# A change to a kernel

A Trainium2 kernel in raw Bass. Each change is traced through the code before it is run; then its result is given, and at the end why.

## The inputs

From the reference program:

~~~python
D_MODEL = 1024
BATCH = 1
SEQ = 1024
DEPTH = 2
CHUNK = 64
HEAD_DIM = 64
N_MIXERS = 2
SWA_Q_HEADS = 16
SWA_KV_HEADS = 4
SWA_WINDOW = 128
SWA_WIN_CHUNKS = SWA_WINDOW // CHUNK
FOX_HEADS = 16
FOX_QBLOCK = 128
D_FF = -(-8 * D_MODEL // (3 * 256)) * 256
ROPE_THETA = 10000.0
RMS_EPS = 1e-6
NEG_INF = -1e30
N_A_LAYERS = (DEPTH + 1) // 2
N_B_LAYERS = DEPTH // 2
kernel_name = "hybrid_swa_sink_fox_trunk"
_drawn_inputs = setup_inputs
def setup_inputs(seed: int = 0) -> dict:
    key = jax.random.key(seed)
    ks = jax.random.split(key, 16)
    f32 = jnp.float32
    D = D_MODEL
    swa_in_w = (SWA_Q_HEADS + 2 * SWA_KV_HEADS) * HEAD_DIM
    fox_in_w = 3 * FOX_HEADS * HEAD_DIM + FOX_HEADS
    x = jax.random.normal(ks[0], (BATCH, SEQ, D), f32)
    norm_mix = 1.0 + 0.05 * jax.random.normal(ks[1], (DEPTH, D), f32)
    norm_ffn = 1.0 + 0.05 * jax.random.normal(ks[2], (DEPTH, D), f32)
    swa_w_in = jax.random.normal(ks[3], (N_A_LAYERS, D, swa_in_w), f32) * D ** -0.5
    swa_sinks = jax.random.normal(ks[4], (N_A_LAYERS, SWA_Q_HEADS), f32)
    swa_w_out = jax.random.normal(ks[5], (N_A_LAYERS, SWA_Q_HEADS * HEAD_DIM, D), f32) * (SWA_Q_HEADS * HEAD_DIM) ** -0.5
    fox_w_in = jax.random.normal(ks[6], (N_B_LAYERS, D, fox_in_w), f32) * D ** -0.5
    fox_f_bias = (jnp.linspace(1.0, 6.0, FOX_HEADS, dtype=f32)[None, :]
                  + 0.1 * jax.random.normal(ks[7], (N_B_LAYERS, FOX_HEADS), f32))
    fox_w_out = jax.random.normal(ks[8], (N_B_LAYERS, FOX_HEADS * HEAD_DIM, D), f32) * (FOX_HEADS * HEAD_DIM) ** -0.5
    ffn_w_gate_up = jax.random.normal(ks[9], (DEPTH, D, 2 * D_FF), f32) * D ** -0.5
    ffn_w_down = jax.random.normal(ks[10], (DEPTH, D_FF, D), f32) * D_FF ** -0.5
    norm_final = 1.0 + 0.05 * jax.random.normal(ks[11], (D,), f32)
    return {"x": x, "norm_mix": norm_mix, "norm_ffn": norm_ffn,
            "swa_w_in": swa_w_in, "swa_sinks": swa_sinks, "swa_w_out": swa_w_out,
            "fox_w_in": fox_w_in, "fox_f_bias": fox_f_bias, "fox_w_out": fox_w_out,
            "ffn_w_gate_up": ffn_w_gate_up, "ffn_w_down": ffn_w_down,
            "norm_final": norm_final}
def setup_inputs(seed=0):
    import zlib
    import numpy as np
    out = dict(_drawn_inputs(seed))
    spreads = {}
    factors = {'swa_sinks': 8.0}
    for name, (base, spread) in spreads.items():
        noise = np.random.default_rng([zlib.crc32(name.encode()), seed]).standard_normal(out[name].shape)
        drawn = base * np.exp(spread * noise) if base else spread * noise
        out[name] = __import__('jax').numpy.asarray(drawn.astype(out[name].dtype))
    for name, factor in factors.items():
        out[name] = (out[name] * factor).astype(out[name].dtype)
    return out
~~~

## The kernel

This version passes the check below. Parts that the changes do not touch are left out, as marked.

~~~python
import numpy as np
from contextlib import ExitStack
import concourse.bass as bass
from concourse import mybir
FP32 = mybir.dt.float32
F32R = mybir.dt.float32r
BF16 = mybir.dt.bfloat16
ALU = mybir.AluOpType
ACT = mybir.ActivationFunctionType
AX = mybir.AxisListType
P = 128
SEQ = 1024
D = 1024
KD = D // P
TT = SEQ // P
HALF = SEQ // 2
HD = 64
CHUNK = 64
SWA_Q, SWA_KV = 16, 4
GQ = SWA_Q // SWA_KV
FOX_H = 16
D_FF = 2816
FT = D_FF // P
DG = 2
DSTEPS = 7 * DG
DP = 4 * DSTEPS
D_REST = FT - KD * DG
# ... lines 28 to 34 stand in the diff
def trunk(nc, x, norm_mix, norm_ffn, swa_w_in, swa_sinks, swa_w_out, fox_w_in, fox_f_bias, fox_w_out,
          w_gate_up, w_down, norm_final, rope, masks, out):
    ctx = ExitStack()
    with ctx:
        base = (nc.sbuf_base + 63) // 64 * 64
        def at(name, kib, shape, dt=FP32):
            return nc.alloc_sbuf_tensor_at(name, shape, dt, offset=base + int(kib * 1024))
        x_t = at("x_t", 0, [P, KD, SEQ])
        fox_p = [[at(f"fox_p{e}{g}", (6 * e, 12 + 8 * e)[g], [P, (6, TT)[g], 2 * P]) for g in range(2)] for e in range(2)]
        swa_p = [at(f"swa_p{i}", 32 + 2 * i, [P, HALF]) for i in range(2)]
        h_hi = at("h_hi", 32, [P, KD, SEQ], F32R)
        h_lo = at("h_lo", 64, [P, KD, SEQ], F32R)
        x_fin = at("x_fin", 32, [P, KD, SEQ])
        score = [at(f"score{i}", (32, 36, 40, 44, 88, 92)[i], [P, SEQ]) for i in range(6)]
        swa_score = [at(f"swa_score{i}", 40 + 2 * i, [P, HALF]) for i in range(4)]
        swa_own = [at(f"swa_own{i}", (136, 48)[i], [P, TT, P]) for i in range(2)]
        swa_crossed = [at(f"swa_crossed{i}", 52 + 4 * i, [P, TT, P]) for i in range(2)]
        fox_loads = [[[at(f"fox_{w}{e}_{n}", k, [P, SEQ], F32R) for w, k in zip(("q_hi", "q_lo", "k"), ks)]
                      for e, ks in enumerate(heads)] + [at(f"fox_v_{n}", kv, [P, TT, P]) if kv else None]
# ... lines 54 to 74 left out
        work_c = at("work_c", 180, [P, SEQ])
# ... lines 76 to 124 left out
        f_bias = small("f_bias", [FOX_H, 1])
        nat_v = small("nat_v", [P, TT])
        nat_y = small("nat_y", [P, TT])
        nat_t = small("nat_t", [P, TT])
        neg_max = [small(f"neg_max{i}", [P, GQ]) for i in range(6)]
        psum_l = [small(f"psum_l{i}", [P, GQ]) for i in range(6)]
        sink_e = [small(f"sink_e{i}", [P, GQ]) for i in range(4)]
        inv_l = [small(f"inv_l{i}", [P, GQ]) for i in range(6)]
        eps_c = small("eps_c", [P, 1])
# ... lines 134 to 139 stand in the diff
        wf_both = at("wf_both", 184 + 0.5, [P, KD, 3 * FOX_H], F32R)
        wf_hi, wf_lo = wf_both[:, :, 0:FOX_H], wf_both[:, :, 2 * FOX_H:3 * FOX_H]
        causal = at("causal", 192, [P, P])
        psum = nc.alloc_psum_tensor("psum", [P, 8 * HALF], FP32)
        bank = [psum[:, i * HALF:(i + 1) * HALF] for i in range(8)]
        x_scr = nc.dram_tensor("x_scr", [P, KD, SEQ], FP32).ap()
        fox_qk = [nc.dram_tensor(f"fox_qk_{w}", [2 * FOX_H * HD, SEQ], FP32).ap() for w in ("hi", "lo")]
        fox_v = nc.dram_tensor("fox_v", [FOX_H // 2 * P, TT, P], FP32).ap()
        hid_scr = nc.dram_tensor("hid_scr", [P, FT, SEQ], FP32).ap()
        t_scr = nc.dram_tensor("t_scr", [P, KH * DG, 4 * HALF], FP32).ap()
        cum_scr = nc.dram_tensor("cum_scr", [FOX_H, SEQ], FP32).ap()
        def sem(name):
            return ctx.enter_context(nc.semaphore(name))
# ... lines 153 to 155 left out
        mm_done = sem("mm_done")
        evac_done = sem("evac_done")
# ... lines 158 to 163 left out
        xin_loaded = [sem(f"xin_loaded{i}") for i in range(TT)]
# ... lines 165 to 168 left out
        h_ready = sem("h_ready")
# ... lines 170 to 177 left out
        rstd_ready = sem("rstd_ready")
        swapped = sem("swapped")
        cos_done = sem("cos_done")
        sin_done = sem("sin_done")
        c_ready = sem("c_ready")
        part_high = sem("part_high")
# ... lines 184 to 189 stand in the diff
        gate_mm = sem("gate_mm")
        gate_v = sem("gate_v")
        gate_a = sem("gate_a")
        gate_stored = sem("gate_stored")
# ... lines 194 to 227 left out
        x_stored = sem("x_stored")
# ... lines 229 to 233 left out
        C_O0 = C_A0 + SWA_IN
        C_F0 = C_O0 + 2 * KD
        C_A1 = C_F0 + KD
        C_O1 = C_A1 + FOX_IN
        C_F1 = C_O1 + 2 * KD
        C_END = C_F1 + KD
        def wait(eng, s, value):
            if not (isinstance(value, int) and value <= 0):
                eng.wait_ge(s, value)
# ... lines 243 to 268 left out
        def a_block(q, i):
            if i in S_OF:
                return a_sum[S_OF[i]][:, :, :]
            strip, k0 = {0: (0, 0), 1: (0, KH), 6: (1, KH)}[i]
# ... lines 273 to 293 left out
        def out_bank(t):
            b = (0, 2, 6)[t % 3]
            return psum[:, b * HALF:b * HALF + D]
        def half(h):
            return slice(h * HALF, (h + 1) * HALF)
        def apart(eng):
            eng.nop(nofuse=True)
        block = ctx.enter_context(nc.Block())
        class Attention:
# ... lines 303 to 315 stand in the diff
                self.p_act, self.p_dve = sem(f"{name}_p_act"), sem(f"{name}_p_dve")
                self.pv_done = sem(f"{name}_pv_done")
                self.oh_done = sem(f"{name}_oh_done")
                self.o_free = sem(f"{name}_o_free")
                self.tiles = [(0, 1), (2, 3), (4,), (5,), (6,), (7,)] if self.fox else [(t,) for t in range(TT)]
# ... lines 321 to 324 left out
                self.blocks = [[[(0, 0, 1), (1, 0, 2)]], [[(2, 0, 3)], [(3, 0, 4)]]] + \
                    [[[(t, 0, 4)], [(t, 4, t - 3)]] for t in range(4, TT)] if self.fox else [[0]] * TT
                self.fills = [len(b) for b in self.blocks]
                self.unit_fills = sum(self.fills)
                self.groups = TT // 2 if self.fox else TT
# ... lines 330 to 353 left out
        swa, fox = Attention("swa"), Attention("fox")
# ... lines 355 to 410 left out
        w_in_view = {"swa": swa_w_in[0].rearrange("(k p) n -> p k n", p=P),
# ... lines 412 to 419 left out
        def _(sp):
            def load_w(c, p, src, n=KD, into=w_raw):
                wait(sp, w_split, c - 1)
                sp.dma_start(into[p][:, 0:n, :], src).then_inc(w_loaded[p], 16)
            def strip(view, m):
                return view[:, :, bass.ds(m * P, P)]
            def load_out_w(c0, view, j):
                load_w(c0 + j, j % 2, strip(view, j % KD))
            def load_out(c0, view, layer):
                sp.wait_ge(mm_done, 2 * (c0 + 1))
# ... lines 430 to 433 left out
            def load_heads(a, u, b):
                wait(sp, a.max_done, 2 * a.steps * (u - 1))
                for e in range(2):
                    q_hi, q_lo, k = fox_operands(u, b)[e]
                    for r in range(2):
                        sp.dma_start(q_hi[rows(r), :].bitcast(FP32), fox_qk[0][bass.ds((2 * u + e) * HD, HD), :])\
                            .then_inc(a.qk_in[b], 16)
                        sp.dma_start(k[rows(r), :].bitcast(FP32), fox_qk[r][bass.ds((FOX_H + 2 * u + e) * HD, HD), :])\
                            .then_inc(a.qk_in[b], 16)
                        sp.dma_start(q_lo[rows(r), :].bitcast(FP32), fox_qk[1][bass.ds((2 * u + e) * HD, HD), :])\
                            .then_inc(a.qk_in[b], 16)
            def load_cum(a, u):
                for e in range(2):
                    wait(sp, a.max_done, a.count(u - 1, e, a.steps - 1) + 1)
                    sp.dma_start(fox_cum(u, e)[:, :], cum_scr[bass.ds(2 * u + e, 1), :].to_broadcast([P, SEQ]))\
                        .then_inc(cum_in[e], 16)
            def load_v(a, u, b):
                wait(sp, a.pv_done, a.groups * (u - 1))
                sp.dma_start(fox_v_of(b)[:, :, :], fox_v[bass.ds(u * P, P), :, :]).then_inc(a.v_in[b], 16)
            def swap_halves(c):
                sp.wait_ge(evac_done, 2 * c + 2)
                wait(sp, c_ready, c)
# ... lines 456 to 462 left out
            def cross_values(i):
                sp.wait_ge(value_high, 2 * (i + 1))
                sp.dma_start(swa_crossed[i][rows(0), 1:TT, :], swa_own[i][rows(0), 1:TT, :]).then_inc(v_crossed[i], 16)
                sp.dma_start(swa_crossed[i][rows(1), 1:TT, :], swa_own[i][rows(1), 0:TT - 1, :]).then_inc(v_crossed[i], 16)
            def load_pair(a, u, b):
                load_heads(a, u, b)
                load_v(a, u, b)
                load_cum(a, u)
            def load_a(layer, j, q):
                r = FT * layer + j
                wait(sp, a_low, NP * (r - 1))
                sp.dma_start(a_raw[q][:, 0, :, :], strip(gu_view[layer], j)).then_inc(a_loaded[q], 16)
                sp.dma_start(a_raw[q][:, 1, :, :], strip(gu_view[layer], FT + j)).then_inc(a_loaded[q], 16)
            def store_hid(layer, j, q):
                sp.wait_ge(hid_done, 2 * (FT * layer + j + 1))
                sp.dma_start(hid_scr[:, bass.ds(j, 1), :], hid_out[q][:, :].unsqueeze(1)).then_inc(hid_stored[q], 16)
# ... lines 479 to 498 left out
            def load_down(layer, c0, stored_x):
# ... lines 500 to 530 left out
                sp.wait_ge(x_stored, stored_x)
# ... lines 532 to 565 left out
                        load_d(0)
                        load_d(1)
                        load_set(3)
                sp.wait_ge(d_prod, base + 48)
                load_set(4)
# ... lines 571 to 589 stand in the diff
                else:
                    for i in range(2):
                        cross_values(i)
                k = 2 if a.fox else 0
                for j in range(2, 4):
                    load_out_w(C_O1 if a.fox else C_O0, w_out_view[a.name], j)
# ... lines 596 to 605 left out
            for t in range(TT):
# ... lines 607 to 617 left out
            for r in range(2):
                sp.dma_start(sinks[rows(r), :], swa_sinks.rearrange("a (n r) -> r a n", r=2)[r].to_broadcast([HD, SWA_Q // 2]),
                             allow_slow_non_contiguous=True).then_inc(const_in, 16)
            load_w(2, 0, strip(w_in_view["swa"], 2))
            for c in range(SWA_IN - SWA_V):
                if c + 3 < SWA_IN:
                    load_w(c + 3, (c + 3) % 2, strip(w_in_view["swa"], c + 3))
# ... lines 625 to 627 left out
            sp.wait_ge(x_stored, 16)
            for j in range(2):
                load_out_w(C_O0, w_out_view["swa"], j)
            attention_loads(swa)
            load_out(C_O0, w_out_view["swa"], 0)
            load_ffn(0, C_F0, 16 * (KD + 1))
            for p in range(2):
                load_w(C_A1 + p, p, strip(w_in_view["fox"], p), into=dw_raw)
            sp.wait_ge(w_split, C_A1 + 2)
# ... lines 637 to 647 stand in the diff
            for t in range(0, TT, 2):
                sp.wait_ge(out_ready[0], t // 2 + 1)
                sp.dma_start(out_view[t], out_tile[t][:, :]).then_inc(out_stored[0], 16)
            for p in range(2):
                sp.wait_ge(out_stored[p], 16 * TT // 2)
        @block.gpsimd
        def _(pool):
# ... lines 655 to 682 left out
            def weight_sums(r, q):
# ... lines 684 to 686 left out
                for n, (dst, in0, in1, op) in enumerate(((0, a10, a11, ALU.add), (1, a00, a10, ALU.subtract),
                                                         (2, a_sum[0][:, :, :], a00, ALU.subtract),
                                                         (3, a01, a_sum[2][:, :, :], ALU.subtract))):
                    wait(pool, a_low, NP * (r - 1) + 3 + n)
                    wait(pool, a_summed, 4 * r + n)
# ... lines 692 to 728 left out
            def sum_squares_out(g):
                used = SQ_USED[g]
                for j in range(2 * KD):
# ... lines 732 to 735 left out
                    wait(pool, sq_used, used)
# ... lines 737 to 757 left out
            def rope_cosine(c):
                pool.wait_ge(evac_done, 2 * c + 2)
                wait(pool, c_ready, c)
# ... lines 761 to 785 left out
        def _(act):
            def high(c, p):
                if isinstance(c, int) and c < SWA_IN:
                    act.wait_ge(w_scaled, c + 1)
                else:
                    act.wait_ge(w_loaded[p], 8 * (c - p) + 16)
                wait(act, mm_done, 2 * c - 2)
                nc.scalar.activation(w_hi[p][:, :, :], w_raw[p][:, :, :], ACT.Copy).then_inc(w_high, 1)
            def d_high(c, p, n=D_REST):
                act.wait_ge(w_loaded[p], 8 * (c - p) + 16)
                wait(act, mm_done, 2 * c - 2)
                nc.scalar.activation(dw_hi[p][:, 0:n, :], dw_raw[p][:, 0:n, :], ACT.Copy).then_inc(w_high, 1)
            def norm_root(k, part=None):
                if k == 0:
                    act.wait_ge(start_sum, TT)
# ... lines 801 to 803 left out
                nc.scalar.activation(nat_y[:, c], norm_ssq(k)[:, c], ACT.Sqrt, bias=eps_c[:, :], scale=1.0 / D)\
                    .then_inc(sd_done, 1)
            def norm_spread(k, part=None):
                rstd = rstd_ffn if k % 2 else rstd_lin
                for h in range(2) if part is None else (part,):
                    act.wait_ge(bc_done, 2 * k + h + 1)
                    nc.scalar.activation(rstd[:, half(h)], bank[6 + h], ACT.Copy).then_inc(rstd_ready, 1)
            def part_high_of(p, before, scale, s, value):
                act.wait_ge(s, value)
                wait(act, stored[p], 16 * (before - p))
                nc.scalar.activation(part_hi[p][:, :], work_c[:, :], ACT.Copy, scale=scale).then_inc(part_high, 1)
            def value_copy(p, n, into, before=None):
                if before is not None:
                    act.wait_ge(stored[p], before)
                for h in range(2):
                    act.wait_ge(part_t, 2 * n + h + 1)
                    nc.scalar.activation(into[p][:, half(h)], bank[4 + h], ACT.Copy).then_inc(value_high, 1)
            def store_part(p, before, dst, m):
# ... lines 822 to 831 stand in the diff
                act.wait_ge(a.max_done, n + 1)
                if a.fox:
                    for i, t in enumerate(a.tiles[s]):
                        sc = score[sl][:, fox_at(t):fox_at(t) + fox_w(t)]
                        last = nc.scalar.activation(sc, sc, ACT.Exp, bias=neg_max[sl][:, i:i + 1], scale=-1.0,
# ... lines 837 to 839 left out
                for b in range(4):
                    at0 = slice(b * P, (b + 1) * P)
                    nc.scalar.activation(swa_score[sl][:, at0], bank[s % 4][:, at0], ACT.Exp,
                                         bias=neg_max[sl][:, b:b + 1], scale=-SCALE,
                                         accum_out=psum_l[sl][:, b:b + 1] if b < 1 else None)
                nc.scalar.activation(sink_e[sl][:, :], sink_e[sl][:, :], ACT.Exp).then_inc(a.exp_done, 1)
            def probs_high(a, u, e, s):
# ... lines 847 to 850 left out
                wait(act, a.pv_done, a.groups * u + g - 1)
# ... lines 852 to 858 left out
                else:
                    nc.scalar.activation(swa_p[par][:, :], tb, ACT.Copy).then_inc(a.p_act, 1)
            def result_high(a, u, e, s):
                g = a.group(s)
                act.wait_ge(a.pv_done, a.groups * u + g + 1)
                if a.fox:
                    apart(act)
                    nc.scalar.activation(o_hi[g // 2][:, bass.ds(u, 1), g % 2 * 2 * P:(g % 2 + 1) * 2 * P],
                                         bank[O_BANK][:, 0:2 * P].unsqueeze(1), ACT.Copy).then_inc(a.oh_done, 1)
                else:
                    nc.scalar.activation(swa_out(o_hi, u, s), swa_result(), ACT.Copy).then_inc(a.oh_done, 1)
# ... lines 870 to 893 left out
            def update_out(c0, g, layer):
                k, r0 = g + 1, FT * layer
                for j in range(2 * KD):
# ... lines 897 to 899 left out
                    act.wait_ge(evac_done, 2 * (c0 + j) + 2)
# ... lines 901 to 905 left out
                    if h:
                        act.dma_start(x_scr[:, m, :], x_t[:, m, :]).then_inc(x_stored, 16)
# ... lines 908 to 917 left out
            def update_ffn(c0, k, c_next=None):
                def pair(i, ahead):
                    for p in range(2):
                        c, m = c0 + 2 * i + p, 2 * i + p
                        for h in range(2):
                            act.wait_ge(evac_done, 2 * c + h + 1)
                            apart(act)
                            dst = (h_hi if c_next else x_fin)[:, bass.ds(m, 1), half(h)]
                            nc.scalar.activation(dst, x_t[:, bass.ds(m, 1), half(h)], ACT.Copy,
                                                 scale=gains[:, k + 1, bass.ds(m, 1)]).then_inc(hi_done, 1)
                            squares(m, k, h)
                        if c_next:
                            act.dma_start(x_scr[:, bass.ds(m, 1), :], x_t[:, bass.ds(m, 1), :]).then_inc(x_stored, 16)
# ... lines 931 to 937 left out
            def weight_high(r, q, i):
# ... lines 939 to 942 left out
                wait(act, *prod_at(r - 1, i))
                nc.scalar.activation(a_hi[i][:, :, :], a_block(q, i), ACT.Copy).then_inc(a_high, 1)
            def block_high(layer, i):
# ... lines 946 to 950 left out
                nc.scalar.activation(b_hi[i][:, :, :], src[:, :, :], ACT.Copy).then_inc(b_high, 1)
            def set_part_high(layer, k):
                act.wait_ge(set_in[k], 16 * (layer + 1))
                nc.scalar.activation(set_hi[k][:, :], set_full[k][:, :], ACT.Copy).then_inc(set_high, 1)
            def down_weight_high(layer, c):
# ... lines 956 to 966 left out
                nc.scalar.activation(a_hi[c % NP][:, :, :], d_operand(g, i, w), ACT.Copy).then_inc(d_ahigh, 1)
            def down_block_high(layer, n):
                act.wait_ge(d_block_in[n % 4], d_loads(layer, n))
                nc.scalar.activation(b_hi[D_SLOT[n]][:, :, :], d_full[D_SLOT[n]][:, :, :], ACT.Copy).then_inc(d_bhigh, 1)
# ... lines 971 to 981 left out
            def products_act(r, q, first=False, last=False, layer=0, c0=0):
                bk = lambda i: prod_bank(q, i)
                act.wait_ge(*prod_at(r, 0))
                wait(act, c_done, 4 * r - 3)
                nc.scalar.activation(p1_keep[:, :], bk(0), ACT.Copy).then_inc(p1_kept, 1)
# ... lines 987 to 992 left out
                wait(act, p57_kept, r)
                nc.scalar.activation(p5_keep[:, :], bk(2), ACT.Copy).then_inc(p5_kept, 1)
# ... lines 995 to 1003 left out
                wait(act, c_done, 4 * r)
                nc.scalar.activation(u2_keep[:, :], bk(4), ACT.Copy).then_inc(u2_kept, 1)
# ... lines 1006 to 1036 left out
            for t in range(TT):
                ps, here = start_ps(t), (slice(None), slice(None), slice(t * P, (t + 1) * P))
                act.wait_ge(xin_t, t + 1)
                nc.scalar.activation(h_hi[here], ps, ACT.Copy)
                nc.scalar.activation(x_t[here], ps, ACT.Copy).then_inc(start_copy, 1)
# ... lines 1042 to 1044 left out
            act.wait_ge(start_copy, TT)
            act.dma_start(x_scr[:, :, :], x_t[:, :, :]).then_inc(x_stored, 16)
# ... lines 1047 to 1056 left out
            act.wait_ge(x_stored, 16)
# ... lines 1058 to 1064 left out
            nc.scalar.activation(wf_hi, wf_raw[:, :, :], ACT.Copy).then_inc(gate_w, 1)
            def fox_in_pair(i, scale, first=False):
                for p in range(2):
                    m = 2 * i + p
                    c = C_A1 + m
                    high(c + 2, p)
                    if not (first and p == 0):
                        store_part(1 - p, m - 1, fox_qk, m - 1)
                    part_high_of(p, m, scale, evac_done, 2 * c + 2)
            fox_in_pair(0, -1.0, True)
            act.wait_ge(gate_v, 6)
            nc.scalar.activation(gate[3][:, :], gate[2][:, :], ACT.Exp).then_inc(gate_a, 1)
            act.wait_ge(gate_v, 7)
            nc.scalar.activation(gate[5][:, :], gate[4][:, :], ACT.Ln).then_inc(gate_a, 1)
            with act.Fori(1, 4) as i:
# ... lines 1080 to 1102 stand in the diff
            update_ffn(C_F1, 3)
            norm_root(4)
            act.wait_ge(newton, NEWTON_STEPS * 7)
            for t in range(1, TT, 2):
                act.wait_ge(out_t, t + 1)
                nc.scalar.activation(out_tile[t][:, :], out_bank(t), ACT.Copy, scale=nat_y[:, t:t + 1])\
# ... lines 1109 to 1112 left out
        def _(dve):
            V = nc.vector
            def low(c, p):
                dve.wait_ge(w_high, c + 1)
                V.tensor_tensor(w_lo[p][:, :, :], w_raw[p][:, :, :], w_hi[p][:, :, :].bitcast(FP32), ALU.subtract)\
                    .then_inc(w_split, 1)
# ... lines 1119 to 1138 left out
            def norm_diag(k, part=None):
# ... lines 1140 to 1142 left out
                V.tensor_tensor(diag[:, c, :], ident[:, :].unsqueeze(1).to_broadcast([P, n, P]),
                                nat_y[:, c].unsqueeze(2).to_broadcast([P, n, P]), ALU.mult).then_inc(diag_done, 1)
            def scale_half(c, h, dst, src):
                dve.wait_ge(mm_done, 2 * c + h + 1)
                V.tensor_tensor(dst[:, half(h)], src, rstd_lin[:, half(h)], ALU.mult).then_inc(evac_done, 1)
            def part_low_of(p, n, scale):
                dve.wait_ge(part_high, n + 1)
# ... lines 1150 to 1160 stand in the diff
                ps = psum[:, e * SEQ:(e + 1) * SEQ]
                dve.wait_ge(a.qk_done, n + 1)
                if a.fox:
                    if s == 0:
                        dve.wait_ge(cum_in[e], 16 * u + 16)
                    apart(dve)
                    for i, t in enumerate(a.tiles[s]):
                        here = slice(fox_at(t), fox_at(t) + fox_w(t))
                        last = V.tensor_tensor_reduce(out=score[sl][:, here], in0=ps[:, here],
                                                      in1=fox_cum(u, e)[:, 0:fox_w(t)],
                                                      scale=SCALE, scalar=3.0e38, op0=ALU.add, op1=ALU.min,
# ... lines 1172 to 1174 left out
                V.tensor_reduce(neg_max[sl][:, :], bank[s % 4].rearrange("p (b w) -> p b w", b=4), AX.X, ALU.min)\
# ... lines 1176 to 1184 left out
            def inverse(a, u, e, s):
# ... lines 1186 to 1191 left out
                else:
                    V.tensor_reduce(psum_l[sl][:, 1:4], swa_score[sl][:, P:4 * P].rearrange("p (b w) -> p b w", b=3),
                                    AX.X, ALU.add).then_inc(a.rows_done, 1)
                    dve.wait_ge(a.rows_done, n + 1)
                    V.tensor_tensor(psum_l[sl][:, :], psum_l[sl][:, :], sink_e[sl][:, :], ALU.add)\
                        .then_inc(a.sum_done, 1)
                    dve.wait_ge(a.sum_done, n + 1)
                    V.reciprocal(inv_l[sl][:, :], psum_l[sl][:, :]).then_inc(a.inv_done, 1)
            def probs_copy(a, u, e, s):
                g = a.group(s)
                if a.fox and s:
                    wait(dve, a.pv_done, a.groups * u + g - 1)
# ... lines 1204 to 1207 left out
                if not a.fox and s % 2:
                    wait(dve, a.pv_done, a.groups * u + g - 1)
                    dve.wait_ge(a.t_done, a.fill(u, e, s) + 1)
                    V.tensor_copy(swa_p[g % 2][:, :], a.bank_of(e, s, 0)[0]).then_inc(a.p_dve, 1)
            def result_low(a, u, e, s):
                g = a.group(s)
                dve.wait_ge(a.oh_done, a.groups * u + g + 1)
                if a.fox:
                    at0 = (slice(None), bass.ds(u, 1), slice(g % 2 * 2 * P, (g % 2 + 1) * 2 * P))
                    V.tensor_tensor(o_lo[g // 2][at0], bank[O_BANK][:, 0:2 * P].unsqueeze(1), o_hi[g // 2][at0].bitcast(FP32),
                                    ALU.subtract).then_inc(a.o_free, 1)
# ... lines 1219 to 1248 left out
            def add_strip(c, m, p):
                for h in range(2):
                    dve.wait_ge(mm_done, 2 * c + h + 1)
                    xs = x_t[:, bass.ds(m, 1), half(h)]
                    V.tensor_tensor(xs, bank[2 * p + h].unsqueeze(1), xs, ALU.add).then_inc(evac_done, 1)
            def update_out(c0, layer, back, k):
                for j in range(2 * KD):
# ... lines 1256 to 1260 left out
                    dve.wait_ge(mm_done, 2 * (c0 + j) + 2)
                    V.tensor_tensor(x_t[:, m, half(h)], bank[j % 4], x_t[:, m, half(h)], ALU.add).then_inc(evac_done, 2)
# ... lines 1263 to 1268 left out
                    if j == KD + 3:
                        dve.wait_ge(rstd_ready, 2 * k + 1)
# ... lines 1271 to 1277 left out
            def update_ffn(c0, c_next=None):
                def low_part(k):
                    for h in range(2):
                        dve.wait_ge(hi_done, 2 * k + h + 1)
                        V.scalar_tensor_tensor(out=h_lo[:, k, half(h)], in0=x_t[:, k, half(h)],
                                               scalar=gains[:, 2, k:k + 1], in1=h_hi[:, k, half(h)].bitcast(FP32),
                                               op0=ALU.mult, op1=ALU.subtract).then_inc(h_ready, 1)
# ... lines 1285 to 1307 left out
            def blocks_dve(layer, k):
                n0, t0 = 4 * layer, 4 * layer
                def mixed(dst, in0, in1):
                    V.tensor_tensor(dst[:, :, :], in0[:, :, :], in1[:, :, :], ALU.subtract).then_inc(t_dve, 1)
                dve.wait_ge(rstd_ready, 2 * k + 2)
# ... lines 1313 to 1331 left out
            def hidden_mixed(layer, r, i):
                n, (even, odd) = 4 * (KH * DG * layer + i), hid_out
                dve.wait_ge(hid_done, 2 * (r + 1))
                wait(dve, t_stored, 16 * (KH * DG * layer + i))
                V.tensor_tensor(t_out[:, 0, :], even[:, half(1)], even[:, half(0)], ALU.subtract).then_inc(t_made, 1)
                V.tensor_tensor(t_out[:, 1, :], odd[:, half(1)], even[:, half(1)], ALU.subtract).then_inc(t_made, 1)
                dve.wait_ge(t_made, n + 1)
                V.tensor_tensor(t_out[:, 2, :], odd[:, half(1)], t_out[:, 0, :], ALU.subtract).then_inc(t_made, 1)
                dve.wait_ge(t_made, n + 3)
                V.tensor_tensor(t_out[:, 3, :], odd[:, half(0)], t_out[:, 2, :], ALU.subtract).then_inc(t_made, 1)
# ... lines 1342 to 1352 left out
            def down_dve(layer, c0):
                base = DP * layer
                for c in range(DP):
# ... lines 1356 to 1361 left out
                    wait(dve, d_add, base + c - 3)
# ... lines 1363 to 1371 left out
            def products_dve(r, j, q, first=False, last=False, layer=0, c0=0):
# ... lines 1373 to 1379 left out
                wait(dve, hid_done, 2 * (r - 1))
# ... lines 1381 to 1387 left out
                wait(dve, c_done, 4 * r - 2)
# ... lines 1389 to 1398 left out
                wait(dve, hid_stored[q], 8 * (r - q))
# ... lines 1400 to 1424 left out
            def ffn(layer, c0, k, stored_x):
# ... lines 1426 to 1430 left out
                dve.wait_ge(x_stored, stored_x)
# ... lines 1432 to 1445 left out
            for t in range(TT):
                here = (slice(None), slice(None), slice(t * P, (t + 1) * P))
                dve.wait_ge(start_copy, t + 1)
                V.tensor_tensor(h_lo[here], start_ps(t), h_hi[here].bitcast(FP32), ALU.subtract).then_inc(h_ready, 1)
                wait(dve, start_sum, t)
# ... lines 1451 to 1456 left out
            dve.wait_ge(rstd_ready, 2)
            def rope_finish(c):
# ... lines 1459 to 1464 left out
                if c == 0:
                    dve.wait_ge(x_stored, 16)
                if c < SWA_Q // 2:
                    V.scalar_tensor_tensor(out=swa_q[:, c, :], in0=work_b[:, :], scalar=-1.0, in1=rope_part[:, :],
                                           op0=ALU.mult, op1=ALU.subtract).then_inc(c_ready, 1)
# ... lines 1470 to 1484 left out
            for p in range(SWA_V):
                c = SWA_IN - SWA_V + p
                wait(dve, value_high, 2 * p)
# ... lines 1488 to 1500 left out
            dve.wait_ge(rstd_ready, 6)
            dve.wait_ge(gate_w, 1)
            V.memset(wf_both[:, :, FOX_H:2 * FOX_H].bitcast(FP32), 0.0).then_inc(gate_w, 1)
            V.tensor_tensor(wf_lo, wf_raw[:, :, :], wf_hi.bitcast(FP32), ALU.subtract).then_inc(gate_w, 1)
            def fox_in_strip(m, p, scale=-1.0):
                wait(dve, part_low, m)
# ... lines 1507 to 1514 left out
            def gate_step(ins):
                gate_at[0] += 1
                ins.then_inc(gate_v, 1)
                dve.wait_ge(gate_v, gate_at[0])
# ... lines 1519 to 1529 left out
            gate_step(V.tensor_tensor(G[1], G[3], G[1], ALU.subtract))
# ... lines 1531 to 1537 left out
            gate_step(V.scalar_tensor_tensor(out=G[5], in0=G[5], scalar=-1.0 / SCALE, in1=G[0],
                                             op0=ALU.mult, op1=ALU.add))
            gate_step(V.memset(G[2], 1.0))
            gate_step(V.tensor_tensor_scan(G[7], G[2], G[5], 0.0, ALU.mult, ALU.add))
            assert gate_at[0] == GATE_STEPS, gate_at
# ... lines 1543 to 1556 stand in the diff
            update_ffn(C_F1)
            norm_factor(4)
            for t in range(0, TT, 2):
                dve.wait_ge(out_t, t + 1)
                V.tensor_scalar(out_tile[t][:, :], out_bank(t), nat_y[:, t:t + 1], None, ALU.mult)\
                    .then_inc(out_ready[0], 1)
        @block.tensor
        def _(pe):
            T = nc.tensor
            def columns(m, k, h):
                return m[k][:, half(h)] if isinstance(m, list) else m[:, k, half(h)]
            def chunk(c, p, n, mh, ml, ready=None, after=None, w=(w_hi, w_lo)):
                whi, wlo = w[0][p], w[1][p]
                pe.wait_ge(w_split, c + 1)
                for h in range(2):
                    wait(pe, evac_done, 2 * c + h - 3)
# ... lines 1573 to 1579 left out
                    last.then_inc(mm_done, 1)
# ... lines 1581 to 1611 left out
            def values_t(c, free):
                pe.wait_ge(evac_done, 2 * c + 2)
                for h in range(2):
                    wait(pe, *free)
# ... lines 1616 to 1619 left out
            def value_chunks(c0, pairs, freed, early=()):
                def pair(i, first):
                    for p in range(2):
                        c = c0 + 2 * i + p
                        n = 2 * i + p
                        def after(h):
                            if h == 0 and not (first and p == 0):
                                values_t(c - 1, freed(n - 1))
                        chunk(c, p, KD, h_hi, h_lo, None, after)
                pair(0, True)
                if pairs > 1:
                    with pe.Fori(1, pairs) as i:
                        pair(i, False)
                if early:
                    pe.wait_ge(const_ready, 4)
                    pe.wait_ge(evac_done, 2 * (c0 + 1))
                for s in early:
                    qk(swa, 0, 0, s)
                values_t(c0 + 2 * pairs - 1, freed(2 * pairs - 1))
# ... lines 1639 to 1642 left out
            def h_wait(base):
                def ready(h, k):
                    pe.wait_ge(h_ready, base + 2 * k + h + 1)
                return ready
            def qk(a, u, e, s, b=0):
                n = a.count(u, e, s)
                at0 = e * SEQ
                wait(pe, a.max_done if a.fox else a.exp_done, n - (1 if a.fox else 3))
# ... lines 1651 to 1653 left out
                if s == 0 and e == 0 and a.fox:
                    pe.wait_ge(a.qk_in[b], 96 * (u - b + 2))
                if a.fox:
                    q_hi, q_lo, key = fox_operands(u, b)[e]
                    for t in a.tiles[s]:
                        qs, w = slice(t * P, (t + 1) * P), fox_w(t)
                        for cc in range(0, w, HALF):
                            ww = min(HALF, w - cc)
                            ps = psum[:, at0 + fox_at(t) + cc:at0 + fox_at(t) + cc + ww]
# ... lines 1663 to 1669 left out
                else:
                    for b in range(4):
                        c = 2 * s + b // 2
                        first = (c - 1) * CHUNK if c % 2 else c * CHUNK
# ... lines 1674 to 1684 left out
            def transposes(a, u, e, s):
# ... lines 1686 to 1688 left out
                for j, blocks in enumerate(a.blocks[s]):
                    tb, ago = a.bank_of(e, s, j)
                    if a.fox:
                        wait(pe, *fox_copied(u, a.local(e, s) + j - ago))
                    else:
                        wait(pe, *swa_copied(n - ago))
# ... lines 1695 to 1702 left out
            def pv(a, u, e, s, b=0):
# ... lines 1704 to 1711 left out
                wait(pe, a.o_free, a.groups * u + g)
                if g == 0 and not a.fox:
                    pe.wait_ge(v_crossed[u // 2], 32)
                if g == 0 and a.fox:
                    pe.wait_ge(a.v_in[b], 8 * (u - b + 2))
# ... lines 1717 to 1737 left out
            def out_early(a, i):
                if i < 2 * a.steps - 2:
                    return
                if i == 2 * a.steps - 2:
                    pe.wait_ge(w_split, (C_O1 if a.fox else C_O0) + 1)
# ... lines 1743 to 1747 left out
            def pair_pe(a, pi, first, last, b=0):
                for i in range(2 * a.steps):
# ... lines 1750 to 1755 left out
                    if done := a_done(a, pi, i, first):
# ... lines 1757 to 1759 left out
            def attention(a):
                pe.wait_ge(const_ready, 4)
                pe.wait_ge(evac_done, 2 * (C_O1 if a.fox else C_O0))
                pe.wait_ge(rstd_ready, 6 if a.fox else 2)
# ... lines 1764 to 1769 stand in the diff
                        for d in (1, 2):
                            pair_pe(a, 2 * i + d, False, False, d % 2)
                pair_pe(a, a.units // 2 - 1, False, True, 1)
            def out_projection(a, c0, k, layer):
# ... lines 1774 to 1776 left out
                for m in range(2):
                    out_first(a, m, range(early_tiles(a), KD), False).then_inc(mm_done, 2)
                for j in range(2, 2 * KD):
                    h, p = j // KD, j % 2
                    pe.wait_ge(w_split, c0 + j + 1)
                    if j >= 4:
                        pe.wait_ge(evac_done, 2 * (c0 + j - 3))
                    for i in range(KD):
                        T.matmul(bank[j % 4], w_hi[p][:, i, :], o_hi[h][:, i, :], start=i == 0, stop=False)
                        T.matmul(bank[j % 4], w_hi[p][:, i, :], o_lo[h][:, i, :], start=False, stop=False)
                        last = T.matmul(bank[j % 4], w_lo[p][:, i, :], o_hi[h][:, i, :], start=False, stop=i == KD - 1)
                    last.then_inc(mm_done, 2)
# ... lines 1789 to 1811 left out
            def products(r, q):
                wait(pe, c_done, 4 * (r - 1))
                for i in range(NP):
                    product(r, q, i)
            def ffn(layer, c0, k):
                r0, b0 = FT * layer, NP * layer
                pe.wait_ge(evac_done, 2 * (c0 - 1))
# ... lines 1819 to 1863 left out
            for t in range(TT):
                pe.wait_ge(xin_loaded[t], 16)
                if t >= 4:
                    pe.wait_ge(start_copy, t - 3)
                    pe.wait_ge(h_ready, t - 3)
                for k in range(KD):
                    at0 = t % 4 * D + k * P
                    last = T.transpose(psum[:, at0:at0 + P], start_x[t][:, k * P:(k + 1) * P], ident[:, :])
                last.then_inc(xin_t, 1)
            def start_wait(h, k):
                if k == 0:
                    pe.wait_ge(h_ready, TT if h else TT // 2 + 1)
                    pe.wait_ge(start_copy, TT if h else TT // 2 + 1)
            linear(C_A0, KD, h_hi, h_lo, start_wait, norm=0)
            linear_rest(C_A0, 5, KD, h_hi, h_lo)
            value_chunks(C_A0 + 10, 1, lambda n: (value_high, 2 * n), range(SWA_EARLY))
            attention(swa)
            out_projection(swa, C_O0, 1, 0)
            ffn(0, C_F0, 1)
            linear(C_A1, KD, h_hi, h_lo, h_wait(TT), norm=2, w=(dw_hi, dw_lo))
            pe.wait_ge(gate_w, 3)
            for h in range(2):
                for k in range(KD):
                    dst = bank[4 + h][0:3 * FOX_H, :]
                    T.matmul(dst, wf_both[:, k, :], h_hi[:, k, half(h)], start=k == 0, stop=False)
# ... lines 1889 to 1895 stand in the diff
            pe.wait_ge(hi_done, 32)
            pe.wait_ge(evac_done, 2 * C_END)
            for t in range(TT):
                if t == 3:
# ... lines 1900 to 1902 left out
                for k in range(KD):
                    last = T.transpose(out_bank(t)[:, k * P:(k + 1) * P], x_fin[:, k, t * P:(t + 1) * P], ident[:, :])
# ... lines 1905 to 1907 left out
def _constants():
    half_d = HD // 2
# ... lines 1910 to 1936 left out
~~~

## The check

Each version is built for the chip and then run in the instruction-level simulator with its race detector on. The run must end, and the outputs must be finite and agree with the reference within bounds. A version can fail by a data race, a semaphore race, a deadlock, NaN or inf, wrong values, a read of memory that it has not written, or a refusal by the build. The simulator fills memory that was never written with NaN and refuses most reads of bytes that still belong to an earlier tile.

## Change 1, to the kernel above

~~~diff
--- before.py
+++ after.py
@@ -28,7 +28,7 @@
 KH = KD // 2
 SWA_IN = (SWA_Q + 2 * SWA_KV) * HD // P
 SWA_V = SWA_KV * HD // P
-FOX_IN = 3 * FOX_H * HD // P
+FOX_IN = 2 * FOX_H * HD // P
 EPS = 1e-6
 SCALE = HD ** -0.5
 BIG = 1e30
@@ -134,6 +134,10 @@
         warm = small("warm", [P, 1])
         start_ssq = small("start_ssq", [P, TT])
         part_hi = [at(f"part_hi{i}", 120 + 4 * i, [P, SEQ], F32R) for i in range(2)]
+        wv_hi = [at(f"wv_hi{g}", (0, 120)[g], [P, KD, HALF], F32R) for g in range(2)]
+        wv_raw = [at(f"wv_raw{g}", (16, 172)[g], [P, KD, HALF]) for g in range(2)]
+        wv_lo = [at(f"wv_lo{g}", (16, 172)[g], [P, KD, HALF], F32R) for g in range(2)]
+        value_out = [at(f"value_out{i}", 196 + 2 * i, [P, HALF]) for i in range(4)]
         value_part = [at(f"value_part{i}", 120 + 4 * i, [P, SEQ]) for i in range(2)]
         part_lo = [at(f"part_lo{i}", 128 + 4 * i, [P, SEQ], F32R) for i in range(2)]
         wf_raw = at("wf_raw", 184, [P, KD, FOX_H])
@@ -184,6 +188,11 @@
         part_low = sem("part_low")
         value_high = sem("value_high")
         part_t = sem("part_t")
+        wv_in = [sem(f"wv_in{g}") for g in range(2)]
+        wv_high = sem("wv_high")
+        wv_low = sem("wv_low")
+        value_mm = sem("value_mm")
+        value_out_done = sem("value_out_done")
         stored = [sem(f"stored{i}") for i in range(2)]
         gate_in = sem("gate_in")
         gate_w = sem("gate_w")
@@ -303,13 +312,15 @@
             def __init__(self, name):
                 self.name, self.fox = name, name == "fox"
                 self.units = FOX_H if self.fox else SWA_KV
-                self.qk_in = [sem(f"{name}_qk_in{e}") for e in range(2)]
-                self.v_in = [sem(f"{name}_v_in{e}") for e in range(2)]
+                if self.fox:
+                    self.qk_in = [sem(f"{name}_qk_in{e}") for e in range(2)]
+                    self.v_in = [sem(f"{name}_v_in{e}") for e in range(2)]
+                else:
+                    self.rows_done = sem(f"{name}_rows_done")
+                    self.sum_done = sem(f"{name}_sum_done")
                 self.qk_done = sem(f"{name}_qk_done")
                 self.max_done = sem(f"{name}_max_done")
                 self.exp_done = sem(f"{name}_exp_done")
-                self.rows_done = sem(f"{name}_rows_done")
-                self.sum_done = sem(f"{name}_sum_done")
                 self.inv_done = sem(f"{name}_inv_done")
                 self.norm_done = sem(f"{name}_norm_done")
                 self.t_done = sem(f"{name}_t_done")
@@ -571,19 +582,25 @@
                 load_set(5)
                 for m in range(2, KD):
                     load_d(m)
+            def load_values(g):
+                v0 = 2 * FOX_H * HD + g * HALF
+                sp.dma_start(wv_raw[g][:, :, :], w_in_view["fox"][:, :, v0:v0 + HALF]).then_inc(wv_in[g], 16)
             def attention_loads(a):
                 if a.fox:
                     sp.wait_ge(gate_stored, 16)
-                    sp.wait_ge(stored[0], 16 * FOX_H + 16)
-                    sp.wait_ge(x_stored, 16 * (2 * KD + 1))
-                    load_pair(a, 0, 0)
-                sp.wait_ge(mm_done, 2 * (C_O1 if a.fox else C_O0))
+                    sp.wait_ge(stored[0], 16 * FOX_H)
+                    load_heads(a, 0, 0)
+                    for p in range(2):
+                        sp.wait_ge(stored[p], 16 * (FOX_H + TT // 2))
+                    load_v(a, 0, 0)
+                    load_cum(a, 0)
+                    sp.wait_ge(value_mm, 2 * TT)
+                    load_pair(a, 1, 1)
+                    for p in range(2):
+                        sp.wait_ge(stored[p], 16 * (FOX_H + TT))
+                else:
+                    sp.wait_ge(mm_done, 2 * C_O0)
                 if a.fox:
-                    load_heads(a, 1, 1)
-                    for p in range(2):
-                        sp.wait_ge(stored[p], 16 * FOX_H + 16 * FOX_H // 4)
-                    load_v(a, 1, 1)
-                    load_cum(a, 1)
                     with sp.Fori(1, a.units // 4) as i:
                         for b in range(2):
                             load_pair(a, 2 * i + b, b)
@@ -637,11 +654,21 @@
             f0 = 3 * FOX_H * HD
             sp.dma_start(wf_raw[:, :, :], w_in_view["fox"][:, :, f0:f0 + FOX_H]).then_inc(gate_in, 16)
             sp.dma_start(f_bias[:, :], fox_f_bias.rearrange("a h -> h a"), allow_slow_non_contiguous=True).then_inc(gate_in, 16)
-            with sp.Fori(1, FOX_IN // 2) as i:
+            for p in range(2):
+                load_w(C_A1 + 2 + p, p, strip(w_in_view["fox"], 2 + p))
+            sp.wait_ge(x_stored, 16 * (2 * KD + 1))
+            sp.wait_ge(h_ready, TT + 2 * KD)
+            sp.wait_ge(rstd_ready, 6)
+            load_values(0)
+            with sp.Fori(2, FOX_IN // 2) as i:
                 for p in range(2):
                     load_w(C_A1 + 2 * i + p, p, strip(w_in_view["fox"], 2 * i + p))
             for j in range(2):
                 load_out_w(C_O1, w_out_view["fox"], j)
+            sp.wait_ge(evac_done, 2 * C_O1)
+            sp.wait_ge(stored[0], 16 * FOX_H)
+            sp.wait_ge(stored[1], 16 * FOX_H)
+            load_values(1)
             attention_loads(fox)
             load_out(C_O1, w_out_view["fox"], 1)
             load_ffn(1, C_F1, 16 * (3 * KD + 1))
@@ -822,10 +849,18 @@
                 act.wait_ge(part_low, before + 1)
                 for t, d in ((part_hi, dst[0]), (part_lo, dst[1])):
                     act.dma_start(d[bass.ds(m * P, P), :], t[p][:, :].bitcast(FP32)).then_inc(stored[p], 16)
-            def store_value(p, m):
-                act.wait_ge(value_high, 2 * (SWA_V + m + 1))
-                act.dma_start(fox_v[bass.ds(m * P, P), :, :].rearrange("p t d -> p (t d)"), value_part[p][:, :])\
-                    .then_inc(stored[p], 16)
+            def values_high(g):
+                act.wait_ge(wv_in[g], 16)
+                nc.scalar.activation(wv_hi[g][:, :, :], wv_raw[g][:, :, :], ACT.Copy).then_inc(wv_high, 1)
+            def value_tile(n):
+                g, t = n // TT, n % TT
+                act.wait_ge(value_mm, n + 1)
+                nc.scalar.activation(value_out[n % 4][:, :], bank[4 + n % 4], ACT.Copy, scale=nat_y[:, t:t + 1])\
+                    .then_inc(value_out_done, 1)
+                act.wait_ge(value_out_done, n + 1)
+                act.wait_ge(stored[n % 2], 16 * (FOX_H + n // 2))
+                act.dma_start(fox_v.rearrange("(u p) t d -> p u t d", p=P)[:, 4 * g:4 * g + 4, t, :],
+                              value_out[n % 4][:, :].rearrange("p (u d) -> p u d", u=4)).then_inc(stored[n % 2], 16)
             def exps(a, u, e, s):
                 n = a.count(u, e, s)
                 sl = a.ring(e, s)
@@ -1080,23 +1115,15 @@
                 fox_in_pair(i, -1.0)
             act.wait_ge(gate_v, GATE_STEPS)
             act.dma_start(cum_scr[:, :], gate[7][:, :]).then_inc(gate_stored, 16)
+            values_high(0)
             with act.Fori(4, 8) as i:
                 fox_in_pair(i, 1.0)
-            def value_pair(i, first=False):
-                for p in range(2):
-                    m = 2 * i + p
-                    high(C_A1 + 16 + m + 2, p)
-                    if first and p == 0:
-                        store_part(1, 15, fox_qk, 15)
-                    else:
-                        store_value(1 - p, m - 1)
-                    value_copy(p, SWA_V + m, value_part, 16 * FOX_H + 8 * (m - p))
             nc.scalar.activation(warm[:, :], eps_c[:, :], ACT.Exp)
-            value_pair(0, True)
-            with act.Fori(1, 4) as i:
-                value_pair(i)
-            store_value(1, FOX_H // 2 - 1)
-            act.wait_ge(x_stored, 16 * (2 * KD + 1))
+            store_part(1, 15, fox_qk, 15)
+            for n in range(2 * TT):
+                value_tile(n)
+                if n == 2:
+                    values_high(1)
             attention(fox)
             update_out(C_O1, 2, 1)
             ffn(1, C_F1, 3)
@@ -1150,11 +1177,10 @@
                 V.scalar_tensor_tensor(out=part_lo[p][:, :], in0=work_c[:, :], scalar=scale,
                                        in1=part_hi[p][:, :].bitcast(FP32), op0=ALU.mult, op1=ALU.subtract)\
                     .then_inc(part_low, 1)
-            def value_strip(c, p, n):
-                dve.wait_ge(value_high, 2 * n)
-                for h in range(2):
-                    scale_half(c, h, work_c, bank[2 * p + h])
-                low(c + 2, p)
+            def values_low(g):
+                dve.wait_ge(wv_high, g + 1)
+                V.tensor_tensor(wv_lo[g][:, :, :], wv_raw[g][:, :, :], wv_hi[g][:, :, :].bitcast(FP32), ALU.subtract)\
+                    .then_inc(wv_low, 1)
             def scores(a, u, e, s):
                 n = a.count(u, e, s)
                 sl = a.ring(e, s)
@@ -1543,14 +1569,11 @@
             with dve.Fori(2, 4) as i:
                 for p in range(2):
                     fox_in_strip(2 * i + p, p)
+            values_low(0)
             with dve.Fori(4, 8) as i:
                 for p in range(2):
                     fox_in_strip(2 * i + p, p, 1.0)
-            dve.wait_ge(part_low, FOX_H)
-            with dve.Fori(0, 4) as i:
-                for p in range(2):
-                    m = 2 * i + p
-                    value_strip(C_A1 + 16 + m, p, SWA_V + m)
+            values_low(1)
             attention(fox)
             update_out(C_O1, 1, 2, 3)
             ffn(1, C_F1, 3, 16 * (3 * KD + 1))
@@ -1764,6 +1787,8 @@
                 for i in range(a.ahead["qk"]):
                     if a.fox or i >= SWA_EARLY:
                         qk(a, *a_step(a, 0, i, False))
+                if a.fox:
+                    pe.wait_ge(value_out_done, 2 * TT)
                 pair_pe(a, 0, True, False)
                 if a.fox:
                     with pe.Fori(0, a.units // 4 - 1) as i:
@@ -1889,7 +1914,19 @@
                     last = T.matmul(dst, wf_both[:, k, :], h_lo[:, k, half(h)], start=False, stop=k == KD - 1)
             last.then_inc(gate_mm, 1)
             linear_rest(C_A1, 8, KD, h_hi, h_lo)
-            value_chunks(C_A1 + 16, 4, lambda n: (value_high, 2 * (SWA_V + n)))
+            for n in range(2 * TT):
+                g, t = n // TT, n % TT
+                tokens, ps = slice(t * P, (t + 1) * P), bank[4 + n % 4]
+                if t == 0:
+                    pe.wait_ge(wv_low, g + 1)
+                wait(pe, value_out_done, n - 3)
+                if n < 2:
+                    pe.wait_ge(gate_v, 2)
+                for k in range(KD):
+                    T.matmul(ps, h_hi[:, k, tokens], wv_hi[g][:, k, :], start=k == 0, stop=False)
+                    T.matmul(ps, h_lo[:, k, tokens], wv_hi[g][:, k, :], start=False, stop=False)
+                    last = T.matmul(ps, h_hi[:, k, tokens], wv_lo[g][:, k, :], start=False, stop=k == KD - 1)
+                last.then_inc(value_mm, 1)
             attention(fox)
             out_projection(fox, C_O1, 3, 1)
             ffn(1, C_F1, 3)
~~~

### Trace

1. The hunks in order.
- `FOX_IN` goes from 24 to 16, so `C_O1 = C_A1 + 16`, and `C_F1` and `C_END` drop by 8.
- New SBUF tensors: `wv_hi` at 0 and 120 KiB (16 KiB each), `wv_raw`/`wv_lo` sharing 16 and 172 KiB, `value_out` at 196 to 204 KiB.
- Six semaphores are added (`wv_in` x2, `wv_high`, `wv_low`, `value_mm`, `value_out_done`).
- `Attention` makes `qk_in`, `v_in` only for fox and `rows_done`, `sum_done` only for swa.
- SP: `load_values`, and a new order of the first fox loads.
- SP main: strips 2 and 3, then three waits and `load_values(0)`, then `Fori(2, 8)`, then `load_values(1)`.
- ACT: `values_high`, `value_tile` replace `store_value`, `value_pair`.
- DVE: `values_low` replaces `value_strip`.
- PE: `value_out_done` wait before `pair_pe`, and 16 token tiles in banks 4 to 7 replace `value_chunks`.

2. Semaphore total. Six are added; four (`qk_in`, `v_in` of swa) and two (`rows_done`, `sum_done` of fox) go, so the count is unchanged. Can a missing attribute be touched? Printed uses of `qk_in` and `v_in` in `qk`/`pv` stand under `a.fox`; `load_heads`, `load_v` are called for fox. `rows_done`, `sum_done` appear in the `else` of `inverse`. Lines 1186-1191 are omitted.

3. Strip counters. `fox_in_pair` runs m = 0..15 and does `high(c + 2, p)`, reaching `C_A1 + 17 = C_O1 + 1`, which are the first two output weights. `fox_in_strip` covers m = 0..15 as well. SP loads 2, 3, then i = 2..7 gives 4..15, then `C_O1`, `C_O1 + 1`. `linear(C_A1, ...)` and `linear_rest(C_A1, 8, ...)` together cover 16 strips. The final `evac_done` is 2*C_O1, agreeing with the fox wait in `attention`.

4. Does `load_values(0)` overwrite live `x_t` (0 to 32 KiB)? It waits `x_stored >= 272`: 16 from the start, 128 from `update_out`, 128 from `update_ffn`, so all stores are finished. `h_ready >= TT + 16` covers the DVE's last `h_lo` read of `x_t`; `rstd_ready >= 6` lies behind the norm-2 sums and hence the squares. `wv_hi[0]` at 0 to 16 is written by ACT after `wv_in[0]`, inheriting these waits. The removed ACT wait on `x_stored` before fox attention is inherited the same way.

5. Could those SP waits stall the producers? Strips 0 and 1 come from `dw_raw` and SP has already waited `w_split >= C_A1 + 2`. Strips 2, 3 and the gate loads are issued before the waits. Nothing printed behind `rstd_ready` needs a later SP load.

6. `load_values(1)` writes 172 to 188, holding `work_c` (180 to 184), `wf_raw` (512 B) and `wf_both` (up to 186 KiB). Waits: `evac_done >= 2*C_O1`, `stored[0]`, `stored[1] >= 256`. Each parity has 8 strips of two DMAs, 8*32 = 256, so strip 15 is stored too, which requires `part_high` and `part_low` of strip 15, the last readers of `work_c`. PE finished the gate matmuls before the later strips. `wv_hi[1]` covers `part_hi` and `part_lo` (120 to 136), whose DMAs have landed. What else sits at 172 to 180 and 186 to 188 is in omitted lines.

7. `values_low` is in place: `wv_lo` equals `wv_raw` byte for byte. ACT's read of raw precedes `wv_high`, which DVE awaits. Input and output have the same pattern and the op is a tensor_tensor, which by the Trainium skill on VectorE has no two-port split mode, so each element is read before its own write. Both inputs start on partition 0.

8. PE, first trips. n = 0 writes bank 4, n = 1 bank 5, both after `gate_v >= 2`; moreover `wv_low >= 1` comes from DVE after all `gate_step` calls, each self-waiting, so gate reads of PSUM by DVE are over. n = 2 writes bank 6 with no `value_out_done` wait. Is `norm_spread` still reading it? SP awaited `rstd_ready >= 6` before `load_values(0)`, and `wv_in`, `wv_high`, `wv_low` carry that to PE. n = 3, bank 7, likewise. n = 4 waits `value_out_done >= 1`; n = 15 waits 12, which is tile 11, the former user of bank 7. Strip evacuation lives in banks 0 to 3.

9. Operands: stationary `h_hi[:, k, tokens]` is [128,128], moving `wv_hi[g][:, k, :]` [128,512], output [128,512] fp32: one full bank. All F32R. Three products hi*hi, lo*hi, hi*lo, with start only at k = 0's first and stop at the last.

10. Scale. Output partition is token t*128+p; `nat_y[:, t:t+1]` is the per-token factor, as in the final `out_tile` code. Is it norm 2's value, complete? DVE finished Newton before `diag`, then PE, then `bc_done`, which ACT awaited in `norm_spread`. Its next writer is norm 3's root on ACT, later in program order. The old value path used `rstd_lin`, built from the same diagonal, with no sign, so no -1 is lost.

11. Layout. Columns begin at 2048 + 512g, i.e. old strips 16 + 4g to 19 + 4g. The DMA view `p u t d` at `4g:4g+4, t` puts unit u, token p into `fox_v[u*128+p, t, :]`, matching what `load_v` reads as [P, TT, P]. Shapes [128,4,128] agree; partitions are outermost.

12. Output ring. n = 0 waits `stored[0] >= 256`; n = 1 `stored[1] >= 256`, after `store_part(1, 15, ...)`. n = 2 waits 272, so store 0 landed before n = 4 rewrites `value_out[0]`. n = 15 waits 16*23. One DMA is in flight per semaphore, so no mixed completion, the hazard the Trainium skill describes for shared DMA semaphores. Are 196 to 204 free? Strip evacuations are finished by then since ACT passed `part_high_of` for 15; the other tenants are not printed.

13. Cross-engine cycle. ACT tiles 0..2 need `wv_low` 1 only; then `values_high(1)` needs `wv_in[1]`, whose SP waits need strip 15 stored, already issued. DVE `values_low(1)` follows, PE n = 8 waits `wv_low >= 2`. At n = 7 PE needs `value_out_done >= 4`, given after `values_high(1)`. No cycle.

14. First fox loads. `load_heads(0)` runs after `stored` = 256 on both. `load_v(0)` and `load_cum(0)` wait 16*(16+4): tiles 0..7, all of g = 0, which holds units 0..3, and retires the 0 to 32 KiB weights. Unit 1 waits `value_mm >= 16`, hence both weight sets are read. Units 2 upward follow 16*24 = 384. Set addresses are mostly omitted. `load_cum(1)` waits on unit 0's max steps, whose inputs SP has already issued. The removed `mm_done` wait is implied by `value_mm`.

15. Attention start. `qk` ahead writes banks 0 to 3 after `evac_done`; transposes and PV wait `value_out_done >= 16`, so banks 4 to 7 are evacuated. `score` over `h_hi` and `fox_p` over `wv_hi[0]` are written after PE signals that follow the value matmuls, and matmuls complete in program order.

16. Weighing. No printed line shows a fault. The riskiest new access is `wv_raw[1]` over `work_c`, closed by `sp.wait_ge(stored[1], 16 * FOX_H)`; after it come unseen neighbours at 172 to 188 and 196 to 204, where an overlap would give a data race. The forecast is a pass.

Verdict before the run: it passes the check (chance of passing: 77 in 100).

### Result

The version passed the check. It also gave the right result on a Trainium2 chip.

## Why change 1 passed

A near version failed with a semaphore race:

~~~text
SemaphoreRace: Activation (I-3332) waits for semaphore $148 value_stored >= 16, which can be met by Activation (I-3315) (incremented it to 16) and also by Activation (I-3329) (incremented it to 64): on hardware the wait may pass after either.
~~~

From that version to this one:

~~~diff
--- before.py
+++ after.py
@@ -194,5 +194,4 @@
         value_mm = sem("value_mm")
         value_out_done = sem("value_out_done")
-        value_stored = sem("value_stored")
         stored = [sem(f"stored{i}") for i in range(2)]
         gate_in = sem("gate_in")
@@ -592,11 +591,12 @@
                     sp.wait_ge(stored[0], 16 * FOX_H)
                     load_heads(a, 0, 0)
-                    sp.wait_ge(value_stored, 16 * TT)
+                    for p in range(2):
+                        sp.wait_ge(stored[p], 16 * (FOX_H + TT // 2))
                     load_v(a, 0, 0)
                     load_cum(a, 0)
                     sp.wait_ge(value_mm, 2 * TT)
-                    sp.wait_ge(stored[1], 16 * FOX_H)
                     load_pair(a, 1, 1)
-                    sp.wait_ge(value_stored, 2 * 16 * TT)
+                    for p in range(2):
+                        sp.wait_ge(stored[p], 16 * (FOX_H + TT))
                 else:
                     sp.wait_ge(mm_done, 2 * C_O0)
@@ -856,10 +856,10 @@
                 g, t = n // TT, n % TT
                 act.wait_ge(value_mm, n + 1)
-                wait(act, value_stored, 16 * (n - 3))
                 nc.scalar.activation(value_out[n % 4][:, :], bank[4 + n % 4], ACT.Copy, scale=nat_y[:, t:t + 1])\
                     .then_inc(value_out_done, 1)
                 act.wait_ge(value_out_done, n + 1)
+                act.wait_ge(stored[n % 2], 16 * (FOX_H + n // 2))
                 act.dma_start(fox_v.rearrange("(u p) t d -> p u t d", p=P)[:, 4 * g:4 * g + 4, t, :],
-                              value_out[n % 4][:, :].rearrange("p (u d) -> p u d", u=4)).then_inc(value_stored, 16)
+                              value_out[n % 4][:, :].rearrange("p (u d) -> p u d", u=4)).then_inc(stored[n % 2], 16)
             def exps(a, u, e, s):
                 n = a.count(u, e, s)
~~~

The likeliest place to break was the four-slot `value_out` ring, since several of its stores can be in flight and they count on semaphores that the strip stores also use. `act.wait_ge(stored[n % 2], 16 * (FOX_H + n // 2))` stands before each `dma_start`. Tile 0 waits for 256, the 8 strips of parity 0 at two DMAs each; tile 2 waits for 272, so store 0 has landed. Each semaphore therefore has at most one value store outstanding. Tile 4 rewrites `value_out[0]` after tile 2's wait, so the slot is free.

The near version put every value store on `value_stored` and waited `16 * (n - 3)` before the copy. At n = 4 that is 16, with stores 0 to 3 possibly all in flight. The message names this wait (>= 16), one increment that brings the count to 16 and another that brings it to 64, which fit stores 0 and 3. The Trainium skill's DMA page gives the same rule: increments of DMAs in flight on one semaphore can fill the count before the earlier one has fully landed, so 16 did not prove store 0 done. SP's `load_v` and later loads now wait on both parities at 320 and then 384, which need all stores of tiles 0 to 7, then of 0 to 15. The near version was not run on a chip.

The trace in hindsight. Step 12 decided it: it found 256, 272 and 16*23 = 368 for the last tile, and that one DMA is in flight per semaphore, so store 0 lands before tile 4 rewrites its slot. Step 14's 320 and 384 recount correctly. Steps 2, 6, 12 and 14 rested partly on left-out lines: `inverse`, the other tenants of 172 to 180, 186 to 188 and 196 to 204 KiB, and the fox load addresses. The simulator's pass shows no conflict there in its run, and the chip gave the right result. Step 16 named `wv_raw[1]` over `work_c` as riskiest; its wait does hold, but the near version's fault lay in the store ring of step 12.

To carry over. When a change stores through a buffer ring with several DMAs outstanding, check that every wait on the stores' semaphore needs the full count of all the stores on it, except those ordered after the wait or after the stores that the wait counts, as two parity semaphores with one store each in flight give here.
